# A change to a kernel

A Trainium2 kernel in Tile for eight cores. Each change is traced through the code before it is run; then its result is given, and at the end why.

## The inputs

From the reference program:

~~~python
D_MODEL = 2048
BATCH = 1
SEQ = 256
DEPTH = 2
CHUNK = 64
N_MIXERS = 2
HEAD_DIM = 64
N_HEADS = D_MODEL // HEAD_DIM
N_KV_HEADS = N_HEADS // 8
GROUP = N_HEADS // N_KV_HEADS
WINDOW = 128
WINDOW_CHUNKS = WINDOW // CHUNK
QKV_DIM = (N_HEADS + 2 * N_KV_HEADS) * HEAD_DIM
ROPE_THETA = 10000.0
LRU_WIDTH = D_MODEL
GATE_BLOCKS = 8
GATE_BLOCK_W = LRU_WIDTH // GATE_BLOCKS
CONV_WIDTH = 4
LRU_C = 8.0
D_FF = 4 * D_MODEL
NORM_EPS = 1e-6
NEG_INF = -1e30
kernel_name = "hybrid_swa_sink_rglru_sqrelu_trunk"
_drawn_inputs = setup_float32
def setup_float32(seed: int = 0) -> dict:
    key = jax.random.key(0)
    ks = iter(jax.random.split(key, 32))
    n_a = (DEPTH + N_MIXERS - 1) // N_MIXERS
    n_b = DEPTH // N_MIXERS
    f32 = jnp.float32
    def nrm(shape, fan_in):
        return jax.random.normal(next(ks), shape, f32) * (fan_in ** -0.5)
    def small(shape, s=0.01):
        return jax.random.normal(next(ks), shape, f32) * s
    x = jax.random.normal(next(ks), (BATCH, SEQ, D_MODEL), f32)
    mix_norm = 1.0 + small((DEPTH, D_MODEL), 0.05)
    mlp_norm = 1.0 + small((DEPTH, D_MODEL), 0.05)
    final_norm = 1.0 + small((D_MODEL,), 0.05)
    a_w_qkv = nrm((n_a, D_MODEL, QKV_DIM), D_MODEL)
    a_b_qkv = small((n_a, QKV_DIM))
    a_sinks = jax.random.normal(next(ks), (n_a, N_HEADS), f32) * 0.5
    a_w_o = nrm((n_a, N_HEADS * HEAD_DIM, D_MODEL), N_HEADS * HEAD_DIM)
    a_b_o = small((n_a, D_MODEL))
    b_w_in = nrm((n_b, D_MODEL, 2 * LRU_WIDTH), D_MODEL)
    b_b_in = small((n_b, 2 * LRU_WIDTH))
    b_conv_w = nrm((n_b, CONV_WIDTH, LRU_WIDTH), CONV_WIDTH)
    b_conv_b = small((n_b, LRU_WIDTH))
    b_gate_a_w = nrm((n_b, GATE_BLOCKS, GATE_BLOCK_W, GATE_BLOCK_W), GATE_BLOCK_W)
    b_gate_a_b = small((n_b, LRU_WIDTH))
    b_gate_x_w = nrm((n_b, GATE_BLOCKS, GATE_BLOCK_W, GATE_BLOCK_W), GATE_BLOCK_W)
    b_gate_x_b = small((n_b, LRU_WIDTH))
    u = jax.random.uniform(next(ks), (n_b, LRU_WIDTH), f32, 0.9, 0.999)
    base = u ** (1.0 / LRU_C)
    b_lambda = jnp.log(base) - jnp.log1p(-base)
    b_w_out = nrm((n_b, LRU_WIDTH, D_MODEL), LRU_WIDTH)
    b_b_out = small((n_b, D_MODEL))
    mlp_w_up = nrm((DEPTH, D_MODEL, D_FF), D_MODEL)
    mlp_w_down = nrm((DEPTH, D_FF, D_MODEL), D_FF)
    return {"x": x, "mix_norm": mix_norm, "mlp_norm": mlp_norm, "final_norm": final_norm,
            "a_w_qkv": a_w_qkv, "a_b_qkv": a_b_qkv, "a_sinks": a_sinks, "a_w_o": a_w_o, "a_b_o": a_b_o,
            "b_w_in": b_w_in, "b_b_in": b_b_in, "b_conv_w": b_conv_w, "b_conv_b": b_conv_b,
            "b_gate_a_w": b_gate_a_w, "b_gate_a_b": b_gate_a_b, "b_gate_x_w": b_gate_x_w,
            "b_gate_x_b": b_gate_x_b, "b_lambda": b_lambda, "b_w_out": b_w_out, "b_b_out": b_b_out,
            "mlp_w_up": mlp_w_up, "mlp_w_down": mlp_w_down}
def setup_float32(seed=0):
    import zlib
    import numpy as np
    out = dict(_drawn_inputs(seed))
    spreads = {}
    factors = {'a_b_qkv': 3.539,
     'a_sinks': 8.0,
     'a_b_o': 3.611,
     'b_b_in': 3.978,
     'b_conv_b': 3.937,
     'b_gate_a_b': 64.0,
     'b_gate_x_b': 29.208,
     'b_b_out': 8.0}
    for name, (base, spread) in spreads.items():
        noise = np.random.default_rng([zlib.crc32(name.encode()), seed]).standard_normal(out[name].shape)
        drawn = base * np.exp(spread * noise) if base else spread * noise
        out[name] = __import__('jax').numpy.asarray(drawn.astype(out[name].dtype))
    for name, factor in factors.items():
        out[name] = (out[name] * factor).astype(out[name].dtype)
    return out
def setup_inputs():
    return {k: jnp.asarray(v).astype(jnp.bfloat16) for k, v in setup_float32(0).items()}
~~~

## The kernel

This version passes the check below.

~~~python
import numpy as np
import ml_dtypes
import concourse.bass as bass
import concourse.tile as tile
from concourse import mybir
BF = mybir.dt.bfloat16
F32 = mybir.dt.float32
ALU = mybir.AluOpType
ACT = mybir.ActivationFunctionType
AX = mybir.AxisListType
D = 2048
RD = D ** -0.5
KT = D // 128
T = 128
DIMS8 = ("core_a", "core_b", "hbm")
def input_shard_spec():
    return {
        "mlp_norm": (None, DIMS8),
        "a_sinks": (None, DIMS8),
        "a_w_o": (None, None, DIMS8),
        "a_b_o": (None, DIMS8),
        "b_conv_w": (None, None, DIMS8),
        "b_conv_b": (None, DIMS8),
        "b_gate_a_w": (None, DIMS8, None, None),
        "b_gate_a_b": (None, DIMS8),
        "b_gate_x_w": (None, DIMS8, None, None),
        "b_gate_x_b": (None, DIMS8),
        "b_lambda": (None, DIMS8),
        "b_w_out": (None, None, DIMS8),
        "b_b_out": (None, DIMS8),
        "mlp_w_up": (None, None, DIMS8),
        "mlp_w_down": (None, DIMS8, None),
    }
def _rope_tables():
    half = 32
    freqs = 10000.0 ** (-np.arange(half, dtype=np.float32) / half)
    ang = np.arange(256, dtype=np.float32)[:, None] * freqs[None, :].astype(np.float32)
    c, s = np.cos(ang), np.sin(ang)
    return np.concatenate([c, c, -s, s], axis=1).astype(np.float32)
def kernel(tc: tile.TileContext, ins: dict, outs: list) -> None:
    nc = tc.nc
    out = outs[0]
    groups = [list(range(8))]
    pe, dve, act, pool = nc.tensor, nc.vector, nc.scalar, nc.gpsimd
    rope_dram = nc.inline_tensor(_rope_tables(), name="rope_tab")
    ident_dram = nc.inline_tensor(np.eye(128).astype(ml_dtypes.bfloat16), name="ident_bf")
    identf_dram = nc.inline_tensor(np.eye(128).astype(np.float32), name="ident_f")
    with (
        tc.sbuf_pool(name="wp", bufs=1) as wp,
        tc.sbuf_pool(name="sb", bufs=1) as sb,
        tc.sbuf_pool(name="tmp", bufs=1) as tp,
        tc.psum_pool(name="psm", bufs=5) as pm,
        tc.psum_pool(name="pss", bufs=3) as psm,
    ):
        pid_sp = nc.sync.partition_id()
        pid_gp = nc.gpsimd.partition_id()
        Ff = [[sb.tile([128, 2048], BF, name=f"F{i}_{t}") for t in range(2)] for i in range(2)]
        Fb = [[Ff[i][t][:, 0:2048].rearrange("p (r f) -> p r f", r=8) for t in range(2)] for i in range(2)]
        ssq_src = [[sb.tile([128, 1], F32, name=f"qs{i}_{t}") for t in range(2)] for i in range(6)]
        ssq_fin = [sb.tile([128, 24], F32, name=f"qf{t}") for t in range(2)]
        ssq_dst = [[sb.tile([128, 8], F32, name=f"qd{i}_{t}") for t in range(2)] for i in range(3)]
        shared = [f[:] for fl in Ff for f in fl] + [q[:] for ql in ssq_dst for q in ql] + [q[:] for q in ssq_fin]
        SYNC = mybir.DependencyInfo(mybir.DependencyClass.Sync, mybir.DependencyReason.DATA)
        chain = []
        pending = []
        def wload(out_ap, in_ap, after=None):
            d = nc.sync.dma_start(out=out_ap, in_=in_ap)
            if len(chain) >= 3:
                tc.add_manual_dep(d.ins, chain[-3].ins.name, SYNC, reason="limits the loads in flight")
            if after is not None:
                tc.add_manual_dep(d.ins, after.ins.name, SYNC, reason="lets the exchange go first")
            chain.append(d)
        def loads(n, after=None):
            for _ in range(min(n, len(pending))):
                pending.pop(0)(after)
                after = None
        xt = [sb.tile([128, D], BF, name=f"x{t}", tag=f"y{t}") for t in range(2)]
        x = ins["x"]
        g0row = sb.tile([16, 128], BF, name="g0row")
        ident = sb.tile([128, 128], BF, name="ident")
        identf = sb.tile([128, 128], F32, name="identf")
        wq = wp.tile([128, KT, 256], BF, name="wq", tag="wA")
        wkv = [wp.tile([128, KT, 64], BF, name=f"wkv{i}") for i in range(2)]
        wqv = ins["a_w_qkv"][0].rearrange("(k p) c -> p k c", p=128)
        bqkv = sb.tile([128, 384], BF, name="bqkv")
        bq = ins["a_b_qkv"]
        rope2 = sb.tile([128, 2, 128], F32, name="rope2")
        rope = [rope2[:, t, :] for t in range(2)]
        sink = sb.tile([128, 4], BF, name="sink")
        NR = 30
        prow = sb.tile([NR, 128], BF, name="prow")
        xs2 = sb.tile([128, 2, 256], BF, name="xs2")
        xs = [xs2[:, t, :] for t in range(2)]
        mask = sb.tile([128, 1024], BF, name="mask")
        pool.memset(mask[:], 0.0)
        pool.memset(mask[0:1, 0:64], 1.0)
        pool.memset(mask[32:33, 64:128], 1.0)
        pool.memset(mask[0:1, 128:640].rearrange("p (h k) -> p h k", h=4)[:, :, 64:128], -1e30)
        m192 = mask[:, 640:1024].rearrange("p (h k) -> p h k", h=2)
        pool.memset(m192[0:1, :, 128:192], -1e30)
        pool.memset(m192[32:33, :, 0:64], -1e30)
        hot = sb.tile([128, 512], BF, name="hot")
        dve.memset(hot[:], 0.0)
        ones_bf = sb.tile([128, 1], BF, name="ones_bf")
        pool.memset(ones_bf[:], 1.0)
        ones_f = sb.tile([128, 128], F32, name="ones_f")
        pool.memset(ones_f[:], 1.0)
        epsb = sb.tile([128, 1], F32, name="epsb")
        pool.memset(epsb[:], 1e-6)
        kz = [sb.tile([128, 2, 128], BF, name=f"kz{t}") for t in range(2)]
        vz = [sb.tile([128, 2, 128], BF, name=f"vz{t}") for t in range(2)]
        vhi = sb.tile([64, 2, 128], BF, name="vhi")
        for z in (*kz, *vz, vhi):
            pool.memset(z[:], 0.0)
        act.dma_start(out=ident[:], in_=ident_dram[:, :])
        act.dma_start(out=g0row[:], in_=ins["mix_norm"][0, :].rearrange("(k p) -> k p", p=128))
        act.preload_act_table_set("natural_log_exp_and_others")
        nc.sync.dma_start(out=xt[0][:], in_=x[0, 0:128, :])
        def kv_load(i):
            nc.sync.dma_start(out=wkv[i][:], in_=wqv[:, :, bass.ds((pid_sp // 2) * 64 + 2048 + 256 * i, 64)])
        for i in range(2):
            nc.sync.dma_start(out=wq[:, 8 * i:8 * i + 8, :], in_=wqv[:, 8 * i:8 * i + 8, bass.ds(pid_sp * 256, 256)])
        nc.sync.dma_start(out=bqkv[:, 0:256], in_=bq[0:1, bass.ds(pid_sp * 256, 256)].broadcast_to([128, 256]))
        nc.sync.dma_start(out=rope2[:], in_=rope_dram[:, :].rearrange("(t p) c -> p t c", p=128))
        for i in range(2):
            kv_load(i)
            nc.sync.dma_start(out=bqkv[:, 256 + 64 * i:320 + 64 * i],
                              in_=bq[0:1, bass.ds((pid_sp // 2) * 64 + 2048 + 256 * i, 64)].broadcast_to([128, 64]))
        nc.sync.dma_start(out=xt[1][:], in_=x[0, 128:256, :])
        pool.dma_start(out=sink[:], in_=ins["a_sinks"][0:1, :].broadcast_to([128, 4]))
        wo = wp.tile([128, KT, 256], BF, name="wo", tag="wo")
        def col_loads(w, view):
            for i in range(2):
                pending.append(lambda a, i=i: wload(w[:, 8 * i:8 * i + 8, :], view[:, 8 * i:8 * i + 8, :], a))
        col_loads(wo, ins["a_w_o"][0].rearrange("(k p) c -> p k c", p=128))
        def prow_load(r, ap, n=2):
            pool.dma_start(out=prow[r:r + n, :], in_=ap)
        def rows(ap):
            return ap.rearrange("(j p) -> j p", p=128)
        pool.dma_start(out=xs2[:], in_=x[0, :, bass.ds(pid_gp * 256, 256)].rearrange("(t p) c -> p t c", p=128))
        prow_load(0, ins["mix_norm"][1, bass.ds(pid_gp * 256, 256)].rearrange("(j p) -> j p", p=128))
        prow_load(2, ins["mlp_norm"].rearrange("l (j p) -> (l j) p", p=128), 4)
        prow_load(6, rows(ins["a_b_o"][0, :]))
        prow_load(8, ins["b_b_in"][0, bass.ds(pid_gp * 256, 256)].rearrange("(j p) -> j p", p=128))
        prow_load(10, ins["b_b_in"][0, bass.ds(pid_gp * 256 + 2048, 256)].rearrange("(j p) -> j p", p=128))
        prow_load(12, ins["b_conv_w"][0].rearrange("w (j p) -> (w j) p", p=128), 8)
        prow_load(20, rows(ins["b_conv_b"][0, :]))
        prow_load(26, rows(ins["b_gate_a_b"][0, :]))
        prow_load(28, rows(ins["b_gate_x_b"][0, :]))
        prow_load(22, rows(ins["b_lambda"][0, :]))
        prow_load(24, rows(ins["b_b_out"][0, :]))
        up = [[None] * 8, [None] * 8]
        dn = [[None] * 4, [None] * 4]
        def up_load(l, i, tag):
            v = ins["mlp_w_up"][l].rearrange("(k p) c -> p k c", p=128)
            b, q = i // 4, i % 4
            def go(a):
                pl = sb if tag.startswith("x") else wp
                up[l][i] = pl.tile([128, 4, 512], BF, name=f"up{l}_{i}", tag=tag)
                wload(up[l][i][:], v[:, 4 * q:4 * q + 4, 512 * b:512 * b + 512], a)
            pending.append(go)
        def dn_load(l, c, tag):
            v = ins["mlp_w_down"][l].rearrange("(m p) c -> p m c", p=128)
            def go(a, i):
                if i == 0:
                    dn[l][c] = wp.tile([128, 8, 512], BF, name=f"dn{l}_{c}", tag=tag)
                n = 8 // parts
                wload(dn[l][c][:, n * i:n * i + n, :], v[:, n * i:n * i + n, 512 * c:512 * c + 512], a)
            parts = 2 + 2 * l
            for i in range(parts):
                pending.append(lambda a, i=i: go(a, i))
        for i in range(8):
            up_load(0, i, f"up{i}")
        for c in range(4):
            dn_load(0, c, f"dn{c}")
        wiv = ins["b_w_in"][0].rearrange("(k p) c -> p k c", p=128)
        wins = {}
        def win_load(a, i, c):
            if c not in wins:
                wins[c] = wp.tile([128, KT, 256], BF, name=f"win{c}", tag=("wB", "wA")[c])
            wload(wins[c][:, 8 * i:8 * i + 8, :],
                  wiv[:, 8 * i:8 * i + 8, bass.ds(pid_sp * 256 + 2048 * c, 256)], a)
        for c in (1, 0):
            for i in range(2):
                pending.append(lambda a, i=i, c=c: win_load(a, i, c))
        gaw = wp.tile([128, 2, 256], BF, name="gaw")
        gxw = wp.tile([128, 2, 256], BF, name="gxw")
        pending.append(lambda a: wload(gaw[:], ins["b_gate_a_w"][0, 0].rearrange("(k p) c -> p k c", p=128), a))
        pending.append(lambda a: wload(gxw[:], ins["b_gate_x_w"][0, 0].rearrange("(k p) c -> p k c", p=128), a))
        wout = wp.tile([128, KT, 256], BF, name="wout")
        col_loads(wout, ins["b_w_out"][0].rearrange("(k p) c -> p k c", p=128))
        for i in range(4):
            up_load(1, i, f"up{i}")
        up_load(1, 4, "xg0")
        up_load(1, 5, "xg1")
        up_load(1, 6, "up6")
        up_load(1, 7, "up7")
        dn_load(1, 0, "wo")
        for c in range(1, 4):
            dn_load(1, c, f"dn{c - 1}")
        fgs = sb.tile([128, 256], BF, name="fgs")
        def late_loads():
            pool.dma_start(out=fgs[:], in_=ins["final_norm"][bass.ds(pid_gp * 256, 256)].unsqueeze(0).broadcast_to([128, 256]))
            pool.dma_start(out=identf[:], in_=identf_dram[:, :])
        g0 = sb.tile([128, 16], F32, name="g0")
        def const_g0():
            pg = psm.tile([128, 16], BF, name="pg", tag="s")
            pe.transpose(pg[:], g0row[:], ident[0:16, 0:16])
            dve.tensor_copy(g0[:], pg[:])
        def mmt(name):
            return pm.tile([128, 512], F32, name=name, tag="m")
        with tc.collective(replica_groups=groups, shared_outs=shared, sems=64) as cc:
            sem_i = [0]
            def send(dst, src, pattern, kind):
                s = cc.sems[sem_i[0]]
                sem_i[0] += 1
                inc = cc.remote_dma_broadcast_einops(dst, src, remote_sem=s, **{kind: pattern})
                cc.wait_inc(s, inc, acquire=[dst])
            last = [None]
            def gather_j(i, t, j, src):
                send(Fb[i][t][:, :, j * 128:(j + 1) * 128], src[:, j * 128:(j + 1) * 128], "R p f -> S p R f", "repeat")
            def gather(dst, src):
                send(dst, src[:], "R p f -> S p R f", "repeat")
            def alltoall(dst, src):
                send(dst, src, "R p S f -> S p R f", "rearrange")
            xgT = [sb.tile([128, KT, T], BF, name=f"xgT{t}", tag=f"xg{t}") for t in range(2)]
            qst = {}
            def qkv_stats(t):
                junk = tp.tile([128, D], BF, name="junk", tag="junk", bufs=1)
                ssq = tp.tile([128, 1], F32, name="ssq0", tag="ssq0")
                act.activation(junk[:], xt[t][:], ACT.Square, accum_out=ssq[:])
                lnv = tp.tile([128, 1], F32, name="lnv", tag="lnv")
                act.activation(lnv[:], ssq[:], ACT.Ln, scale=1.0 / D, bias=epsb[:])
                s1 = tp.tile([128, 1], F32, name="s1", tag="s1", bufs=2)
                act.activation(s1[:], lnv[:], ACT.Exp, scale=-0.5)
                qst[t] = s1
            def qkv_trans(t, b, half=None):
                for s in (range(2) if half is None else (half,)):
                    pt = psm.tile([128, 4, 128], BF, name="pt", tag="s")
                    k0 = b * 8 + s * 4
                    for i in range(4):
                        pe.transpose(pt[:, i, :], xt[t][:, (k0 + i) * 128:(k0 + i + 1) * 128], ident[:])
                    dve.tensor_tensor(xgT[t][:, k0:k0 + 4, :], pt[:],
                                      g0[:, k0:k0 + 4].unsqueeze(2).broadcast_to([128, 4, 128]), ALU.mult)
            def warm(n):
                pw = mmt("warm")
                for i in range(n):
                    pe.matmul(pw[:], hot[:, 0:128], hot[:], start=(i == 0), stop=(i == n - 1))
            def qkv_mm(t, which):
                for n in which:
                    p = mmt("pq")
                    w, wd = (wq, 256) if n == 0 else (wkv[n - 1], 64)
                    for k in range(KT):
                        pe.matmul(p[:, 0:wd], xgT[t][:, k, :], w[:, k, :], start=(k == 0), stop=(k == KT - 1))
                    qst[t, n] = p
            def qkv_half(t, b):
                if b == 0:
                    p = mmt("pq1")
                    for n, (c0, wd) in enumerate(((0, 256), (256, 64), (320, 64))):
                        qst[t, n] = p[:, c0:c0 + wd]
                for k in range(8 * b, 8 * b + 8):
                    for n in (1, 2, 0):
                        pe.matmul(qst[t, n], xgT[t][:, k, :], (wq if n == 0 else wkv[n - 1])[:, k, :],
                                  start=(k == 0 and n == 1), stop=(k == KT - 1 and n == 0))
            def qkv_rope(t, n):
                s1 = qst[t]
                nh, c0 = (4, 0) if n == 0 else (1, 256)
                wd = 64 * nh
                qk = tp.tile([128, wd], F32, name="qk", tag=f"qk{n}")
                dve.scalar_tensor_tensor(qk[:], qst[t, n][:, 0:wd], s1[:], bqkv[:, c0:c0 + wd], ALU.mult, ALU.add)
                v5 = qk[:].rearrange("p (h two d) -> p h two d", h=nh, two=2)
                ta = tp.tile([128, nh, 64], F32, name="ta", tag=f"ta{n}")
                tb = tp.tile([128, nh, 2, 32], F32, name="tb", tag=f"tb{n}")
                cosb = rope[t][:, 0:64].unsqueeze(1).broadcast_to([128, nh, 64])
                dve.tensor_tensor(ta[:], qk[:].rearrange("p (h d) -> p h d", h=nh), cosb, ALU.mult)
                for w in range(2):
                    sn = rope[t][:, 64 + 32 * w:96 + 32 * w].unsqueeze(1).broadcast_to([128, nh, 32])
                    dve.tensor_tensor(tb[:, :, w, :], v5[:, :, 1 - w, :], sn, ALU.mult)
                tbv = tb[:].rearrange("p h two d -> p h (two d)")
                if n == 0:
                    qb = tp.tile([128, 4, 64], BF, name="qb", tag="qb")
                    dve.tensor_tensor(qb[:], ta[:], tbv, ALU.add)
                else:
                    qb = tp.tile([128, 2, 64], BF, name="kb", tag="kb")
                    for i in range(2):
                        dve.tensor_tensor(qb[:, i:i + 1, :], ta[:], tbv, ALU.add)
                qst[t, n] = qb
            def v_head(t):
                v = tp.tile([128, 64], F32, name="vf", tag="vf")
                dve.scalar_tensor_tensor(v[:], qst[t, 2][:, 0:64], qst[t][:], bqkv[:, 320:384], ALU.mult, ALU.add)
                for i in range(2):
                    act.activation(vz[t][:, i, 64 * i:64 * i + 64], v[:], ACT.Copy)
                    if t == 0:
                        act.activation(vhi[:, i, 64 * i:64 * i + 64], v[64:128, :], ACT.Copy)
            def q_heads(t):
                ptq = psm.tile([128, 2, 128], BF, name="ptq", tag="s")
                qbf = qst[t, 0][:].rearrange("p h d -> p (h d)")
                for i in range(2):
                    pe.transpose(ptq[:, i, :], qbf[:, 128 * i:128 * i + 128], ident[:])
                qT = tp.tile([128, 2, 128], BF, name="qT", tag="qT", bufs=2)
                dve.tensor_copy(qT[:], ptq[:])
                qst[t, "qT"] = qT
            def k_head(t):
                ptk = psm.tile([128, 128], BF, name="ptk", tag="s")
                pe.transpose(ptk[:], qst[t, 1][:].rearrange("p h d -> p (h d)"), ident[:])
                for i in range(2):
                    act.activation(kz[t][64 * i:64 * i + 64, i, :], ptk[64 * i:64 * i + 64, :], ACT.Copy)
            nsink = sb.tile([128, 4], F32, name="nsink")
            def neg_sink():
                dve.tensor_scalar(nsink[:], sink[:], -1.0, None, ALU.mult)
            att = {}
            def attn_scores(t):
                qT = qst[t, "qT"]
                W = 128 if t == 0 else 192
                m4 = tp.tile([128, 4], F32, name="m4", tag="m4")
                sc = []
                for g in range(2):
                    ps = mmt(f"ps{t}{g}")
                    if t == 0:
                        pe.matmul(ps[:, 0:256], mask[:, 0:128], mask[:, 128:384], start=True, stop=False)
                        pe.matmul(ps[:, 0:256], qT[:, g, :], kz[0][:].rearrange("p a b -> p (a b)"), start=False, stop=True)
                    else:
                        pe.matmul(ps[:, 0:384], mask[:, 0:128], mask[:, 640:1024], start=True, stop=False)
                        ps2 = ps[:, 0:384].rearrange("p (i k) -> p i k", i=2)
                        pe.matmul(ps2[:, :, 0:64], qT[:, g, :], kz[0][:, :, 64:128], start=False, stop=False)
                        pe.matmul(ps2[:, :, 64:192], qT[:, g, :], kz[1][:], start=False, stop=True)
                    dve.tensor_reduce(m4[:, 2 * g:2 * g + 2], ps[:, 0:2 * W].rearrange("p (h k) -> p h k", h=2), AX.X, ALU.max)
                    sc += [ps[:, i * W:(i + 1) * W] for i in range(2)]
                nm = tp.tile([128, 4], F32, name="nm", tag="nm")
                dve.scalar_tensor_tensor(nm[:], m4[:], -0.125, nsink[:], ALU.mult, ALU.min)
                sd = tp.tile([128, 4], F32, name="sd", tag="sd")
                dve.tensor_tensor(sd[:], sink[:], nm[:], ALU.add)
                att[t] = (sc, nm, sd, W)
            def attn_exp(t):
                sc, nm, sd, W = att[t]
                es = tp.tile([128, 4], F32, name="es", tag="es")
                P = tp.tile([128, 4, W], F32, name="P", tag="junk", bufs=1)
                sm = tp.tile([128, 4], F32, name="sm", tag="sm")
                for h in range(4):
                    act.activation(P[:, h, :], sc[h], ACT.Exp, scale=0.125, bias=nm[:, h:h + 1], accum_out=sm[:, h:h + 1])
                    if h == 0:
                        act.activation(es[:], sd[:], ACT.Exp)
                Pb = tp.tile([128, 4, W], BF, name="Pb", tag="Pb", bufs=1)
                att[t] = (P, sm, es, Pb, W)
            def attn_norm(t, g):
                P, sm, es, Pb, W = att[t]
                q = slice(2 * g, 2 * g + 2)
                den = tp.tile([128, 2], F32, name="den", tag="den", bufs=2)
                dve.tensor_tensor(den[:], sm[:, q], es[:, q], ALU.add)
                dve.reciprocal(den[:], den[:])
                dve.tensor_tensor(Pb[:, q, :], P[:, q, :], den[:].unsqueeze(2).broadcast_to([128, 2, W]), ALU.mult)
            def attn_tr(t, g):
                Pb, W = att[t][3], att[t][4]
                o = W - 128
                pt = psm.tile([128, 2, 128], BF, name="ptp", tag="s")
                for i in range(2):
                    pe.transpose(pt[:, i, :], Pb[:, 2 * g + i, o:o + 128], ident[:])
                PT1 = tp.tile([128, 2, 128], BF, name="PT1", tag="PT1", bufs=2)
                dve.tensor_copy(PT1[:], pt[:])
                PT0 = None
                if t == 1:
                    PT0 = tp.tile([64, 2, 128], BF, name="PT0", tag="PT0", bufs=2)
                    pt0 = psm.tile([64, 2, 128], BF, name="ptp0", tag="s")
                    for i in range(2):
                        pe.transpose(pt0[:, i, :], Pb[:, 2 * g + i, 0:64], ident[:])
                    act.activation(PT0[:], pt0[:], ACT.Copy)
                att[t, g] = (PT1, PT0)
            def attn_pv(t, g):
                PT1, PT0 = att[t, g]
                po = mmt("po")
                if t == 1:
                    for i in range(2):
                        pe.matmul(po[:, 0:128], vhi[:, i, :], PT0[:, i, :], start=(i == 0), stop=False)
                for i in range(2):
                    pe.matmul(po[:, 0:128], vz[t][:, i, :], PT1[:, i, :], start=(t == 0 and i == 0), stop=(i == 1))
                if g == 0:
                    att[t, "ao"] = tp.tile([128, 256], BF, name="ao", tag="ao", bufs=2)
                ao = att[t, "ao"]
                last[0] = dve.tensor_copy(ao[:, g * 128:(g + 1) * 128], po[:, 0:128])
                gather_j(0, t, g, ao)
            cols = sb.tile([128, NR], F32, name="cols")
            xb = [sb.tile([128, 2, T], F32, name=f"xb{t}", tag=f"xb{t}") for t in range(2)]
            def setup_cols():
                pp = psm.tile([128, NR], BF, name="pp", tag="s")
                pe.transpose(pp[:], prow[:], ident[0:NR, 0:NR])
                dve.tensor_copy(cols[:], pp[:])
            def setup_x(t):
                px = psm.tile([128, 2, T], BF, name="px", tag="s")
                for j in range(2):
                    pe.transpose(px[:, j, :], xs[t][:, j * 128:(j + 1) * 128], ident[:])
                for j in range(2):
                    dve.tensor_scalar(xb[t][:, j, :], px[:, j, :], cols[:, 6 + j:7 + j], None, ALU.add)
                resid_gain((0, t), xb[t], 2)
            h = [[sb.tile([128, 2, T], F32, name=f"h{i}_{t}") for t in range(2)] for i in range(2)]
            fin_sem = {}
            def send_fin(t, dst, src):
                if t not in fin_sem:
                    fin_sem[t] = [cc.sems[sem_i[0]], 0, []]
                    sem_i[0] += 1
                f = fin_sem[t]
                f[1] += cc.remote_dma_broadcast_einops(dst, src, remote_sem=f[0], repeat="R p f -> S p R f")
                f[2].append(dst)
            def gather_small(dst, src):
                send(dst.unsqueeze(2), src[:], "R p f -> S p R f", "repeat")
            sqs = {}
            def square(i, t, j, ht):
                if j == 0:
                    sqs[i, t] = tp.tile([128, 2, T], BF, name="sq", tag="sq", bufs=2)
                act.activation(sqs[i, t][:, j, :], ht, ACT.Square)
            def ssq_send(i, t):
                pq = psm.tile([128, 1], F32, name="pssq", tag="s")
                for j in range(2):
                    pe.matmul(pq[:], sqs[i, t][:, j, :], ones_bf[:], start=(j == 0), stop=(j == 1))
                last[0] = act.activation(ssq_src[i][t][:], pq[:], ACT.Copy, scale=1.0 / D)
                gather_small(ssq_dst[i][t][:], ssq_src[i][t])
            def tot_col(ap, name):
                tot = tp.tile([128, 1], F32, name=name, tag=name)
                dve.tensor_reduce(tot[:], ap, AX.X, ALU.add)
                return tot
            def scale_row(i, t, pw, name):
                tot = tot_col(ssq_dst[i][t][:], "tot")
                b = tp.tile([128, 128], F32, name=name, tag=name)
                pb = psm.tile([128, 128], F32, name="pb", tag="s")
                if pw == -1.0:
                    dve.tensor_scalar(tot[:], tot[:], 1e-6, None, ALU.add)
                    dve.reciprocal(tot[:], tot[:])
                pe.matmul(pb[:], tot[:].broadcast_to([128, 128]), identf[:], start=True, stop=True)
                if pw == -1.0:
                    act.activation(b[:], pb[:], ACT.Copy)
                else:
                    act.activation(b[:], pb[:], ACT.Ln, bias=epsb[:])
                    act.activation(b[:], b[:], ACT.Exp, scale=pw)
                return b
            def scale_col(ap, pw, name):
                tot = tot_col(ap, "totc")
                b = tp.tile([128, 1], F32, name=name, tag=name)
                if pw == -1.0:
                    dve.tensor_scalar(b[:], tot[:], 1e-6, None, ALU.add)
                    dve.reciprocal(b[:], b[:])
                else:
                    act.activation(b[:], tot[:], ACT.Ln, bias=epsb[:])
                    act.activation(b[:], b[:], ACT.Exp, scale=pw)
                return b
            KORD = [2 * r + j for j in range(2) for r in range(8)]
            def feat(i, t):
                return Fb[i][t].rearrange("p r (j f) -> p (r j) f", j=2)
            rgs = {}
            def resid_gain(key, resid, gc):
                rgs[key] = tp.tile([128, 2, T], F32, name="rgain", tag=f"rgain{key[1]}")
                for j in range(2):
                    dve.tensor_scalar(rgs[key][:, j, :], resid[:, j, :], cols[:, gc + j:gc + j + 1], None, ALU.mult)
            def proj(i, t, w, resid, gc):
                hg = tp.tile([128, 256], BF, name="hg", tag="hg", bufs=2)
                sv = feat(0, t)
                for j in range(2):
                    po = psm.tile([128, T], F32, name="pproj", tag="s")
                    for n, k in enumerate(KORD):
                        pe.matmul(po[:], w[:, k, j * 128:(j + 1) * 128], sv[:, k, :], start=(n == 0), stop=(n == KT - 1))
                    last[0] = dve.scalar_tensor_tensor(hg[:, j * 128:(j + 1) * 128], po[:], cols[:, gc + j:gc + j + 1],
                                                       rgs[i, t][:, j, :], ALU.mult, ALU.add)
                    gather_j(1, t, j, hg)
                    dve.tensor_tensor(h[0][t][:, j, :], po[:], resid[:, j, :], ALU.add)
                    square(i, t, j, h[0][t][:, j, :])
            hids = {}
            def upq(l, t, b, q, hook=None, at=8):
                ps = mmt("upx")
                sv = feat(1, t)
                hooks = hook if isinstance(hook, dict) else {at: hook} if hook is not None else {}
                for n, k in enumerate(KORD):
                    if n in hooks:
                        hooks[n]()
                    for m in range(2):
                        c = 256 * q + 128 * m
                        pe.matmul(ps[:, m * 128:(m + 1) * 128], up[l][4 * b + k // 4][:, k % 4, c:c + 128], sv[:, k, :],
                                  start=(n == 0 and m == 0), stop=(n == KT - 1 and m == 1))
                def evac():
                    if (l, t) not in hids:
                        hids[l, t] = sb.tile([128, 8, T], BF, name=f"hid{l}_{t}", tag=f"hid{t}")
                    r = tp.tile([128, 256], F32, name="relu", tag="relu", bufs=2)
                    act.activation(r[:], ps[:, 0:256], ACT.Relu)
                    m0 = 4 * b + 2 * q
                    dve.tensor_tensor(hids[l, t][:, m0:m0 + 2, :], ps[:, 0:256].rearrange("p (m f) -> p m f", m=2),
                                      r[:].rearrange("p (m f) -> p m f", m=2), ALU.mult)
                return evac
            def up_half(l, t, b):
                for q in range(2):
                    upq(l, t, b, q)()
            ys = {}
            def down(t, j, p):
                if (0, t) not in ys:
                    ys[0, t] = sb.tile([128, 8, 256], BF, name=f"y0_{t}", tag=f"y{t}")
                y, hid = ys[0, t], hids[0, t]
                ps = mmt("dn")
                for mh in range(2):
                    for n in range(4):
                        c, i = 2 * p + n // 2, 2 * (n % 2) + j
                        for m in range(4 * mh, 4 * mh + 4):
                            pe.matmul(ps[:, n * 128:(n + 1) * 128], dn[0][c][:, m, i * 128:(i + 1) * 128], hid[:, m, :],
                                      start=(m == 0 and n == 0), stop=(m == 7 and n == 3))
                last[0] = act.activation(y[:, 4 * p:4 * p + 4, j * 128:(j + 1) * 128], ps[:].rearrange("p (s f) -> p s f", s=4), ACT.Copy)
                if p == 1:
                    send(Fb[0][t][:, :, j * 128:(j + 1) * 128], y[:, :, j * 128:(j + 1) * 128], "R p S f -> S p R f", "rearrange")
            CUTS = (((0, 128), (128, 128)), ((0, 128), (128, 96), (224, 32)))
            UNITS = ((0, 64), (64, 64), (128, 96), (224, 32))
            def fin_view(i, t, q):
                c0, n = CUTS[t][q]
                return Ff[i][t][:, 8 * c0:8 * (c0 + n)].rearrange("p (r f) -> p r f", r=8)
            def down_tok(t, u):
                if (1, t) not in ys:
                    ys[1, t] = sb.tile([128, 8, 256], BF, name=f"yt{t}", tag=f"y{t}")
                y, hid = ys[1, t], hids[1, t]
                o, w = UNITS[u]
                parts = [(mmt("dn"), (0, 1, 2, 3))] if u < 2 else [(mmt("dn"), (0, 1)), (mmt("dn"), (2, 3))]
                for pi, (ps, cs) in enumerate(parts):
                    for mh in range(2):
                        for c in cs:
                            for m in range(4 * mh, 4 * mh + 4):
                                wv = dn[1][c][:, m, :].rearrange("p (s f) -> p s f", s=2)[:, :, o:o + w]
                                cc0 = (c - cs[0]) * 2 * w
                                pe.matmul(ps[:, cc0:cc0 + 2 * w].rearrange("p (s f) -> p s f", s=2), hid[:, m, :], wv,
                                          start=(m == 0 and c == cs[0]), stop=(m == 7 and c == cs[-1]))
                    pv = ps[:, 0:len(cs) * 2 * w].rearrange("p (s f) -> p s f", f=w)
                    s0 = 4 * pi
                    if u < 2 or pi == 1:
                        act.activation(y[:, s0:s0 + 4, o:o + w], pv[:, 0:4, :], ACT.Copy)
                    if u < 2:
                        dve.tensor_copy(y[:, 4:8, o:o + w], pv[:, 4:8, :])
                    elif pi == 0:
                        dve.tensor_copy(y[:, 0:4, o:o + w], pv[:, 0:4, :])
                if u >= 1:
                    q = u - 1
                    c0, n = CUTS[t][q]
                    send(fin_view(0, t, q), y[:, :, c0:c0 + n], "R p S f -> S p R f", "rearrange")
            def down_wide(t, j, p):
                if (1, t) not in ys:
                    ys[1, t] = sb.tile([128, 8, 256], BF, name=f"yt{t}", tag=f"y{t}")
                y, hid = ys[1, t], hids[1, t]
                ps = mmt("dn")
                for n in range(2):
                    for m in range(8):
                        w = dn[1][2 * p + n][:, m, :].rearrange("p (s f) -> p s f", s=2)[:, :, 128 * j:128 * j + 128]
                        pe.matmul(ps[:, n * 256:(n + 1) * 256].rearrange("p (s f) -> p s f", s=2), hid[:, m, :], w,
                                  start=(m == 0 and n == 0), stop=(m == 7 and n == 1))
                pv = ps[:].rearrange("p (s f) -> p s f", s=4)
                act.activation(y[:, 4 * p:4 * p + 2, 128 * j:128 * j + 128], pv[:, 0:2, :], ACT.Copy)
                last[0] = dve.tensor_copy(y[:, 4 * p + 2:4 * p + 4, 128 * j:128 * j + 128], pv[:, 2:4, :])
                if p == 1:
                    c0, n = CUTS[t][j]
                    send(fin_view(0, t, j), y[:, :, c0:c0 + n], "R p S f -> S p R f", "rearrange")
            def reduce_setup(t):
                s2b = scale_row(0, t, -1.0, f"s2b{t}")
                sg = []
                rgs[3, t] = tp.tile([128, 2, T], F32, name="rgain3", tag=f"rgain{t}")
                for j in range(2):
                    sg.append(tp.tile([128, T], F32, name="s2g", tag=f"s2g{j}", bufs=2))
                    dve.tensor_scalar(sg[j][:], s2b[:], cols[:, j:j + 1], None, ALU.mult)
                    dve.tensor_scalar(rgs[3, t][:, j, :], h[0][t][:, j, :], cols[:, j:j + 1], None, ALU.mult)
                return s2b, sg
            def reduce(t, j, s2b):
                ps = psm.tile([128, T], F32, name="ysum", tag="s")
                for r in range(8):
                    pe.matmul(ps[:], ident[:], Fb[0][t][:, r, j * 128:(j + 1) * 128], start=(r == 0), stop=(r == 7))
                if j == 0:
                    rgs[1, t] = tp.tile([128, 256], BF, name="hg2", tag="hg", bufs=2)
                hg = rgs[1, t]
                tm = tp.tile([128, T], F32, name="tm", tag="tm", bufs=2)
                dve.tensor_tensor(tm[:], ps[:], s2b[1][j][:], ALU.mult)
                last[0] = dve.tensor_tensor(hg[:, j * 128:(j + 1) * 128], tm[:], rgs[3, t][:, j, :], ALU.add)
                gather_j(1, t, j, hg)
                dve.tensor_tensor(tm[:], ps[:], s2b[0][:], ALU.mult)
                dve.tensor_tensor(h[1][t][:, j, :], tm[:], h[0][t][:, j, :], ALU.add)
                square(1, t, j, h[1][t][:, j, :])
            def add_bout(t):
                for j in range(2):
                    dve.tensor_scalar(h[1][t][:, j, :], h[1][t][:, j, :], cols[:, 24 + j:25 + j], None, ALU.add)
                resid_gain((2, t), h[1][t], 4)
            htok = {}
            def htok_stage(t):
                pt = psm.tile([128, 2, 128], F32, name="pht", tag="s")
                for j in range(2):
                    pe.transpose(pt[:, j, :], h[0][t][:, j, :], identf[:])
                htok[t] = sb.tile([128, 2, 128], F32, name=f"htok{t}", tag=f"xb{t}")
                act.activation(htok[t][:], pt[:], ACT.Copy)
            def fin_sum(t, q, s2):
                c0, n = CUTS[t][q]
                ps = psm.tile([128, 192], F32, name="ysum", tag="s")
                pv = fin_view(0, t, q)
                for r in range(8):
                    pe.matmul(ps[:, 0:n], ident[:], pv[:, r, :], start=(r == 0), stop=(r == 7))
                hn = tp.tile([128, 192], F32, name="hn", tag="hn", bufs=2)
                dve.scalar_tensor_tensor(hn[:, 0:n], ps[:, 0:n], s2[:], htok[t][:].rearrange("p a b -> p (a b)")[:, c0:c0 + n], ALU.mult, ALU.add)
                hb = tp.tile([128, n], BF, name="hb", tag=f"hb{q}", bufs=2)
                dve.tensor_tensor(hb[:], hn[:, 0:n], fgs[:, c0:c0 + n], ALU.mult)
                send_fin(t, Fb[1][t][:, :, c0:c0 + n], hb[:])
                sq = tp.tile([128, 192], F32, name="sqf", tag="sqf")
                act.activation(sq[:, 0:n], hn[:, 0:n], ACT.Square, scale=RD, accum_out=ssq_src[3 + q][t][:])
                send_fin(t, ssq_fin[t][:, 8 * q:8 * q + 8].unsqueeze(2), ssq_src[3 + q][t][:])
            def fin_out(t):
                cc.wait_inc(fin_sem[t][0], fin_sem[t][1], acquire=fin_sem[t][2])
                sc = scale_col(ssq_fin[t][:, 0:8 * len(CUTS[t])], -0.5, "scf")
                ot = sb.tile([128, 8, 256], BF, name=f"ot{t}", tag=f"xg{t}")
                for b in range(4):
                    dst = ot[:, 2 * b:2 * b + 2, :]
                    dve.tensor_scalar(dst, Fb[1][t][:, 2 * b:2 * b + 2, :], sc[:], None, ALU.mult)
                    (nc.sync if b % 2 == 0 else act).dma_start(
                        out=out[0, t * 128:(t + 1) * 128, b * 512:(b + 1) * 512], in_=dst.rearrange("p r f -> p (r f)"))
            xc_in = [sb.tile([128, 3 + 256], F32, name=f"xc{j}") for j in range(2)]
            hs = [sb.tile([128, 256], F32, name=f"hs{j}") for j in range(2)]
            clam = sb.tile([128, 2], F32, name="clam")
            cbx = sb.tile([128, 2], F32, name="cbx")
            zero = sb.tile([128, 4], F32, name="zero")
            pool.memset(zero[:], 0.0)
            def rg_setup():
                for j in range(2):
                    dve.tensor_scalar(xc_in[j][:, 0:3], zero[:, 0:3], cols[:, 10 + j:11 + j], None, ALU.subtract)
                sw = tp.tile([128, 2], F32, name="sw", tag="sw")
                dve.tensor_tensor(sw[:], cols[:, 12:14], cols[:, 14:16], ALU.add)
                for w in range(2, 4):
                    dve.tensor_tensor(sw[:], sw[:], cols[:, 12 + 2 * w:14 + 2 * w], ALU.add)
                dve.tensor_tensor(sw[:], sw[:], cols[:, 10:12], ALU.mult)
                dve.tensor_tensor(cbx[:], sw[:], cols[:, 20:22], ALU.add)
                lam = cols[:, 22:24]
                nl = tp.tile([128, 2], F32, name="nl", tag="nl")
                dve.tensor_scalar(nl[:], lam, -1.0, None, ALU.mult)
                ab = tp.tile([128, 2], F32, name="ab", tag="ab")
                dve.tensor_tensor(ab[:], lam, nl[:], ALU.min)
                e = tp.tile([128, 2], F32, name="el", tag="el")
                act.activation(e[:], ab[:], ACT.Exp)
                l1 = tp.tile([128, 2], F32, name="l1", tag="l1")
                act.activation(l1[:], e[:], ACT.Ln, bias=1.0)
                mxl = tp.tile([128, 2], F32, name="mxl", tag="mxl")
                dve.tensor_scalar(mxl[:], nl[:], 0.0, None, ALU.max)
                sp = tp.tile([128, 2], F32, name="sp", tag="sp")
                dve.tensor_tensor(sp[:], mxl[:], l1[:], ALU.add)
                dve.tensor_scalar(clam[:], sp[:], -8.0, None, ALU.mult)
            rg = {}
            def win_mm(t, c, hook=None, at=8):
                win = wins[c // 2]
                c = c % 2
                sv = feat(1, t)
                ps = mmt("win")
                for n, k in enumerate(KORD):
                    if hook is not None and n == at:
                        hook()
                    pe.matmul(ps[:, 0:128], win[:, k, c * 128:(c + 1) * 128], sv[:, k, :], start=(n == 0), stop=(n == KT - 1))
                return ps[:, 0:128]
            def rg_x(t):
                o = 3 + t * T
                xc = tp.tile([128, 2, T], F32, name="xcv", tag="xcv")
                xcb = tp.tile([128, 2, T], BF, name="xcb", tag="xcb", bufs=2)
                got = []
                def srow():
                    got.append(scale_row(1, t, -0.5, f"sb{t}"))
                def conv(j, w):
                    if w == 0:
                        dve.tensor_scalar(xc[:, j, :], xc_in[j][:, o - 3:o - 3 + T], cols[:, 12 + j:13 + j], cbx[:, j:j + 1], ALU.mult, ALU.add)
                        return
                    dst = xc if w < 3 else xcb
                    dve.scalar_tensor_tensor(dst[:, j, :], xc_in[j][:, o - 3 + w:o - 3 + w + T], cols[:, 12 + 2 * w + j:13 + 2 * w + j],
                                             xc[:, j, :], ALU.mult, ALU.add)
                ps = win_mm(t, 2)
                srow()
                dve.tensor_tensor(xc_in[0][:, o:o + T], ps, got[0][:], ALU.mult)
                ps = win_mm(t, 3)
                conv(0, 0)
                dve.tensor_tensor(xc_in[1][:, o:o + T], ps, got[0][:], ALU.mult)
                for w in range(4):
                    if w > 0:
                        conv(0, w)
                    conv(1, w)
                rg[t] = (got[0], xc, xcb)
            zs = {}
            def rg_gates(t):
                xcb = rg[t][2]
                pgs = [mmt("gates") for _ in range(2)]
                for k in range(2):
                    for g, w in enumerate((gaw, gxw)):
                        for e in range(2):
                            pe.matmul(pgs[g][:, e * 128:(e + 1) * 128], w[:, k, e * 128:(e + 1) * 128], xcb[:, k, :],
                                      start=(k == 0 and e == 0), stop=(e == 1 and k == 1))
                z = []
                for g in range(2):
                    z.append(tp.tile([128, 2, T], F32, name=f"sg{g}", tag=f"sg{g}"))
                    for e in range(2):
                        dve.tensor_scalar(z[g][:, e, :], pgs[g][:, e * 128:(e + 1) * 128], cols[:, 26 + 2 * g + e:27 + 2 * g + e], -80.0, ALU.add, ALU.max)
                zs[t] = z
            def rg_y(t):
                ps = mmt("winy")
                sv = feat(1, t)
                for j in range(2):
                    for n, k in enumerate(KORD):
                        if j == 0 and n == 10:
                            rg_gates(t)
                        pe.matmul(ps[:, j * 128:(j + 1) * 128], wins[0][:, k, j * 128:(j + 1) * 128], sv[:, k, :],
                                  start=(j == 0 and n == 0), stop=(n == KT - 1 and j == 1))
                return ps
            rst = {}
            def rg_mid(t):
                sbr, _, xcb = rg[t]
                ps = rg_y(t)
                z = zs[t]
                mu = tp.tile([128, 2, T], F32, name="mu", tag="mu")
                a = tp.tile([128, 2, T], F32, name="av", tag="av")
                u = tp.tile([128, 2, T], F32, name="u", tag="u")
                yb = tp.tile([128, 2, T], F32, name="yb", tag="yb")
                yc = tp.tile([128, 2, T], F32, name="yc", tag="yc")
                e = tp.tile([128, 2, T], F32, name="y2", tag="y2")
                act.activation(z[0][:], z[0][:], ACT.Exp, scale=-1.0)
                act.activation(z[0][:], z[0][:], ACT.Ln, bias=1.0)
                act.activation(z[0][:], z[0][:], ACT.Exp, scale=-1.0)
                for j in range(2):
                    act.activation(a[:, j, :], z[0][:, j, :], ACT.Exp, scale=clam[:, j:j + 1])
                dve.tensor_tensor(yb[:], ps[:, 0:256].rearrange("p (j f) -> p j f", j=2), sbr[:].unsqueeze(1).broadcast_to([128, 2, T]), ALU.mult)
                for j in range(2):
                    dve.tensor_scalar(yb[:, j, :], yb[:, j, :], cols[:, 8 + j:9 + j], None, ALU.add)
                dve.tensor_scalar(yc[:], yb[:], -10.0, 10.0, ALU.max, ALU.min)
                dve.tensor_tensor(e[:], yc[:], yc[:], ALU.mult)
                act.activation(z[1][:], z[1][:], ACT.Exp, scale=-1.0)
                act.activation(z[1][:], z[1][:], ACT.Ln, bias=1.0)
                dve.scalar_tensor_tensor(mu[:], a[:], -1.0, a[:], ALU.mult, ALU.mult)
                dve.scalar_tensor_tensor(e[:], e[:], 1.0 / 0.044715, yc[:], ALU.add, ALU.mult)
                dve.tensor_scalar(mu[:], mu[:], 1.0, 1e-18, ALU.add, ALU.max)
                act.activation(e[:], e[:], ACT.Exp, scale=-1.5957691216057308 * 0.044715)
                act.activation(mu[:], mu[:], ACT.Ln)
                act.activation(e[:], e[:], ACT.Ln, bias=1.0)
                dve.scalar_tensor_tensor(u[:], mu[:], 0.5, z[1][:], ALU.mult, ALU.subtract)
                act.activation(u[:], u[:], ACT.Exp)
                act.activation(e[:], e[:], ACT.Exp, scale=-1.0)
                dve.tensor_tensor(u[:], u[:], xcb[:], ALU.mult)
                rst[t] = (a, u, e, yb)
            def rg_c(t):
                a, u, e, yb = rst[t]
                ho = tp.tile([128, 256], BF, name="ho", tag="ao", bufs=2)
                init = [0.0 if t == 0 else hs[j][:, T - 1:T] for j in range(2)]
                for j in range(2):
                    dve.tensor_tensor_scan(hs[j][:, t * T:(t + 1) * T], a[:, j, :], u[:, j, :], init[j], ALU.mult, ALU.add)
                    if j == 0:
                        dve.tensor_tensor(yb[:], yb[:], e[:], ALU.mult)
                    last[0] = dve.tensor_tensor(ho[:, j * T:(j + 1) * T], hs[j][:, t * T:(t + 1) * T], yb[:, j, :], ALU.mult)
                    gather_j(0, t, j, ho)
            ET = mybir.EngineType
            with tc.manual_schedule(engines={ET.PE, ET.Pool, ET.DVE, ET.Activation, ET.SP}):
                loads(4)
                qkv_stats(0)
                warm(7)
                const_g0()
                qkv_trans(0, 0)
                qkv_trans(0, 1)
                warm(1)
                qkv_mm(0, (0,))
                qkv_rope(0, 0)
                warm(3)
                qkv_mm(0, (1,))
                qkv_rope(0, 1)
                neg_sink()
                q_heads(0)
                warm(2)
                k_head(0)
                warm(1)
                attn_scores(0)
                qkv_mm(0, (2,))
                attn_exp(0)
                warm(2)
                qkv_trans(1, 0)
                v_head(0)
                warm(3)
                qkv_half(1, 0)
                attn_norm(0, 0)
                attn_norm(0, 1)
                attn_tr(0, 0)
                warm(2)
                attn_tr(0, 1)
                attn_pv(0, 0)
                attn_pv(0, 1)
                loads(2, last[0])
                qkv_stats(1)
                qkv_trans(1, 1)
                setup_cols()
                setup_x(0)
                warm(2)
                proj(0, 0, wo, xb[0], 2)
                loads(7, last[0])
                qkv_half(1, 1)
                ssq_send(0, 0)
                qkv_rope(1, 1)
                qkv_rope(1, 0)
                v_head(1)
                e0 = upq(0, 0, 0, 0)
                k_head(1)
                q_heads(1)
                attn_scores(1)
                setup_x(1)
                e0()
                attn_exp(1)
                e0 = upq(0, 0, 0, 1)
                for g in range(2):
                    attn_norm(1, g)
                e0()
                e0 = upq(0, 0, 1, 0, {6: lambda: attn_tr(1, 0), 8: lambda: attn_tr(1, 1), 12: lambda: attn_pv(1, 0)})
                attn_pv(1, 1)
                loads(2, last[0])
                e0()
                rg_setup()
                late_loads()
                upq(0, 0, 1, 1)()
                proj(0, 1, wo, xb[1], 2)
                loads(5, last[0])
                down(0, 0, 0)
                down(0, 1, 0)
                ssq_send(0, 1)
                s20 = reduce_setup(0)
                upq(0, 1, 0, 0)()
                down(0, 0, 1)
                loads(1, last[0])
                down(0, 1, 1)
                s21 = reduce_setup(1)
                reduce(0, 0, s20)
                loads(1, last[0])
                e0 = upq(0, 1, 0, 1, lambda: reduce(0, 1, s20), 13)
                e0()
                loads(2, last[0])
                upq(0, 1, 1, 0, lambda: ssq_send(1, 0), 13)()
                loads(8, last[0])
                rg_x(0)
                upq(0, 1, 1, 1)()
                rg_mid(0)
                down(1, 0, 0)
                down(1, 1, 0)
                rg_c(0)
                loads(1, last[0])
                down(1, 0, 1)
                add_bout(0)
                proj(2, 0, wout, h[1][0], 4)
                loads(1, last[0])
                down(1, 1, 1)
                loads(1, last[0])
                ssq_send(2, 0)
                upq(1, 0, 0, 0, lambda: reduce(1, 0, s21), 8)()
                loads(1, last[0])
                upq(1, 0, 0, 1, lambda: reduce(1, 1, s21), 6)()
                upq(1, 0, 1, 0, lambda: ssq_send(1, 1), 6)()
                loads(16, last[0])
                rg_x(1)
                upq(1, 0, 1, 1)()
                rg_mid(1)
                rg_c(1)
                htok_stage(0)
                down_wide(0, 0, 0)
                down_wide(0, 1, 0)
                add_bout(1)
                s20 = scale_col(ssq_dst[2][0][:], -1.0, "s2c0")
                down_wide(0, 0, 1)
                proj(2, 1, wout, h[1][1], 4)
                down_wide(0, 1, 1)
                ssq_send(2, 1)
                fin_sum(0, 0, s20)
                upq(1, 1, 0, 0)()
                fin_sum(0, 1, s20)
                htok_stage(1)
                upq(1, 1, 0, 1)()
                s21 = scale_col(ssq_dst[2][1][:], -1.0, "s2c1")
                up_half(1, 1, 1)
                fin_out(0)
                down_tok(1, 0)
                down_tok(1, 1)
                down_tok(1, 2)
                fin_sum(1, 0, s21)
                down_tok(1, 3)
                fin_sum(1, 1, s21)
                fin_sum(1, 2, s21)
                fin_out(1)
~~~

## The check

Each version is built for the chip and then run in the instruction-level simulator with its race detector on. The run must end, and the outputs must be finite and agree with the reference within bounds. A version can fail by a data race, a semaphore race, a deadlock, NaN or inf, wrong values, a read of memory that it has not written, or a refusal by the build. The simulator fills memory that was never written with NaN and refuses most reads of bytes that still belong to an earlier tile. Tile gives a tile its slot at its first write; tiles of one tag take their slots in the order in which the code first writes them, while other ready work may be reordered; a deadlock over slots is found when the kernel is built. The race detector takes semaphore waits and drains, with what follows from them, as order. Queue order serves between TensorE's matmuls and transposes, except in the row-tile case below; on another engine it does not order a compute instruction's write after an earlier compute instruction's read, whatever the distance. It also counts as data races, when nothing orders them, two engines on one PSUM bank and 32-partition quadrant, reads included; two matmuls from different row tiles of one tiling mode into one bank and quadrant; and two Pool instructions in which different Q7 cores both read or both write the same 16 partitions, the cores being counted from each operand's start partition. A wait on an engine's compute instruction covers its earlier compute instructions. Most reads of SBUF or PSUM bytes last written under another tensor's name are refused, padding included.

## Change 1, to the kernel above

~~~diff
--- before.py
+++ after.py
@@ -827,23 +827,21 @@
                 down(1, 0, 0)
                 down(1, 1, 0)
                 rg_c(0)
-                loads(1, last[0])
                 down(1, 0, 1)
+                down(1, 1, 1)
                 add_bout(0)
                 proj(2, 0, wout, h[1][0], 4)
-                loads(1, last[0])
-                down(1, 1, 1)
-                loads(1, last[0])
+                reduce(1, 0, s21)
+                reduce(1, 1, s21)
+                upq(1, 0, 0, 0, lambda: ssq_send(1, 1), 10)()
+                loads(16, last[0])
+                upq(1, 0, 0, 1)()
                 ssq_send(2, 0)
-                upq(1, 0, 0, 0, lambda: reduce(1, 0, s21), 8)()
-                loads(1, last[0])
-                upq(1, 0, 0, 1, lambda: reduce(1, 1, s21), 6)()
-                upq(1, 0, 1, 0, lambda: ssq_send(1, 1), 6)()
-                loads(16, last[0])
                 rg_x(1)
-                upq(1, 0, 1, 1)()
+                upq(1, 0, 1, 0)()
                 rg_mid(1)
                 rg_c(1)
+                upq(1, 0, 1, 1)()
                 htok_stage(0)
                 down_wide(0, 0, 0)
                 down_wide(0, 1, 0)
~~~

### Trace

1. The diff has three effects, in its order.
 - After `rg_c(0)`, `loads(1, last[0])` goes and `down(1, 1, 1)` moves up: tags `y1` and "m", and a send into `Fb[0][1]`.
 - After `proj(2, 0, ...)`, two more `loads(1)` go. Both `reduce(1, j, s21)` calls become direct calls (tags "s", "hg", "tm", "sq"). `upq(1, 0, 0, 0)` now hooks `ssq_send(1, 1)` at 10, and `loads(16, last[0])` follows it. The `loads(1)` that stood after this `upq` is gone too.
 - `ssq_send(2, 0)` and `rg_x(1)` move later. `upq(1, 0, 1, 0)` loses its hook, and `upq(1, 0, 1, 1)` goes behind `rg_c(1)`.

2. Early `down(1, 1, 1)`: does its send overwrite `Fb[0][1]` while a peer still reads it? The prior reader is `proj(0, 1, wo, ...)`, through `feat(0, 1)`. `hids[0, 1]` comes from `upq(0, 1, ...)`, which needs `feat(1, 1)`, and that is gathered from every core's `proj(0, 1)`. Each core gathers j=1 after its matmuls for j=1, so the peers have finished reading. Closed.

3. `reduce(1, 0)` and `reduce(1, 1)` gather into `Fb[1][1]`. Could a peer still be in `upq(0, 1, ...)`? The summed `Fb[0][1]` needs every core's `down(1, j, 1)`, which reads that core's complete `hids[0, 1]`. Those reads are therefore over. Later, `rg_c(1)` writes `Fb[0][1]` after `rg_x(1)` has received every core's reduce output. Closed.

4. Tag "sq", `bufs=2`: `sqs[2, 0]` is written in `proj(2, 0)` and `sqs[1, 1]` in the reduces. Both are live until `ssq_send(1, 1)` and then `ssq_send(2, 0)`. The previous tile, `sqs[1, 0]`, was consumed by `ssq_send(1, 0)`; the next, `sqs[2, 1]`, comes after both sends. Two slots suffice. Tag "hg" keeps its order: `proj(2, 0)`, `reduce(1)`, `proj(2, 1)`.

5. The hook at 10 puts a matmul into `pssq` inside the group of `upx`. These are two live PSUM tiles, each padded to a bank, so the start flag of one does not clear the other's bits. The Trainium skill's page on PSUM limits that clearing to one bank. Closed.

6. Four `loads(1)` calls vanished. Does `loads(16)` still drain `pending`? The entries, counted:
 - `wo` 2 (0–1)
 - `up_load(0, i)` 8 (2–9)
 - `dn_load(0, c)`, with `parts = 2 + 2 * l` = 2, four times: 8 (10–17)
 - `win_load` 4 (18–21)
 - `gaw`, `gxw` 2 (22–23)
 - `wout` 2 (24–25)
 - `up_load(1, i)` 8 (26–33)
 - `dn_load(1, c)`, with parts = 4, four times: 16 (34–49)

 The total is 50.

7. The pops before the hunk are 4, 2, 7, 2, 5, 1, 1, 2, 8, which sum to 32. Before the change, four single pops gave 36 and `loads(16)` took the remaining 14 through `min(n, len(pending))`. After the change, 18 remain and `loads(16, last[0])` pops 16, entries 32 to 47. No `loads` call follows in the printed tail. Entries 48 and 49 are never issued.

8. What are 48 and 49? `dn_load(1, 3, "dn2")` holds 46–49. Part i=0 creates `dn[1][3]`, and with `n = 8 // parts` = 2 the parts write m 0:2, 2:4, 4:6 and 6:8. Parts 0 and 1 run; m 4:6 and 6:8 are not written. The slot of tag `dn2` earlier held `dn0_2`, written in full and read by `down`.

9. Who reads the missing half? `down_wide(0, 0, 0)` has p=0 and uses `dn[1][0]` and `dn[1][1]`, both complete. `down_wide(0, 0, 1)` has `2 * p + n` = 2 and then 3. For n=1, `for m in range(8)` reads `dn[1][3][:, m, :]`. Trips m=0 to 3 are valid; m=4 reads bytes last written under `dn0_2`. `down_wide(0, 1, 1)` and `down_tok(1, u)` with c=3 repeat it.

10. Does anything stop earlier? `upq(1, 0, 0, 0)` and `upq(1, 0, 0, 1)` use `up[1][0..3]`, from entries 26–29, already loaded. `upq(1, 0, 1, 0)` uses `up[1][4..7]`; entries 32 and 33 are popped just before, so none is None. Their old tags `up6` and `up7` were last read in `upq(0, 1, 1, 1)`. Tag `wo` was last read by `proj(0, 1)`, and `dn0` to `dn2` by `down(1, 1, 1)`, now ahead of the loads. No slot waits on a later reader.

11. Weighing: the exchanges and the slots close. The missing two loads are certain on every schedule. The first meeting is the m=4 matmul of `down_wide(0, 0, 1)`, which reads a part of `dn1_3` that has no writer and whose slot holds `dn0_2` bytes. The forecast is a refused read of another tile's data, ahead of any comparison of values.

Verdict before the run: it reads memory that it has not written, or goes out of bounds (chance of passing: 2 in 100).

### Result

The version read memory that it had not written, or went out of bounds.

~~~text
concourse.bass_interp.WorkerFailure: Worker process crashed during simulation: 1 (exit code 1), 2 (exit code 1), 3 (exit code 1), 4 (exit code 1), 5 (exit code 1), 6 (exit code 1), 7 (exit code 1), 8 (exit code 1)
Worker 1 raised RuntimeError: Attempt to read data for sbuf tensor dn1_3_1747 (id: 215) accessed memory that's potentially conflicting with
- dn0_2_817 (line 166, id: 146)
(The other workers' errors are in this exception's `raised`, and on stderr.)
~~~

## Why change 1 failed

Another version passed the same check. Against the failing version:

~~~diff
--- before.py
+++ after.py
@@ -834,7 +834,7 @@
                 reduce(1, 0, s21)
                 reduce(1, 1, s21)
                 upq(1, 0, 0, 0, lambda: ssq_send(1, 1), 10)()
-                loads(16, last[0])
+                loads(99, last[0])
                 upq(1, 0, 0, 1)()
                 ssq_send(2, 0)
                 rg_x(1)
~~~

The change deletes four `loads(1, last[0])` calls but keeps `loads(16, last[0])`. `pending` receives 2+8+8+4+2+2+8+16 = 50 entries. The calls ahead of the hunk pop 4+2+7+2+5+1+1+2+8 = 32. In the passing kernel the four single calls bring this to 36, so the last call needs only 14. Now 18 remain, `range(min(n, len(pending)))` takes 16, and no later call pops the rest.

The two left over belong to `dn_load(1, 3, "dn2")`. With `parts = 2 + 2 * l` = 4 and `n = 8 // parts` = 2, they would have filled m 4:6 and 6:8 of `dn1_3`. The tile took its slot at the first part, and that slot still holds `dn0_2`. The first read of the gap is likely m=4, n=1 in `down_wide(0, 0, 1)`; the message names the two tiles but no instruction. The rule is the check's refusal of bytes last written under another tensor's name.

`loads(99, last[0])` drains all 18 and cures the fault. A chip would be harmed too (not run): by the code, those matmuls would multiply layer 1's hidden values by layer 0's leftover weights.

The trace in hindsight. The forecast was right. Steps 6 to 9 decided it: 50 entries, 32 popped earlier, 18 left, 16 taken, and `dn1_3` short of m 4:6 and 6:8 over `dn0_2`, the pair in the message. These numbers recount correctly.

Step 10 has one false clause: "`dn0` to `dn2` by `down(1, 1, 1)`". That call has p=1, so `c, i = 2 * p + n // 2, ...` gives tiles 2 and 3; the tiles under tags `dn0` and `dn1` are last read by `down(1, 1, 0)`. That reader also stands ahead of the loads, so the finding holds. Step 1 is also wrong that `rg_x(1)` moves later: it stood behind `upq(1, 0, 1, 0)` and now stands ahead of it; the verdict does not rest on this.

The repaired version's pass settles, for the simulator, the doubts closed in steps 2 to 5.

To carry over. When a change removes or moves calls that pop a fixed number of queued loads, recount the whole queue against all remaining pops, and name the tile part whose load is left over and its first reader.
